# Retimed attention schedule: item slots, softmax-denominator and finish turns, output splits and up-projection weight splits

A Trainium2 kernel in raw Bass, reviewed for correctness before it was run.

## The reference

~~~python
import jax, jax.numpy as jnp
from jax import lax
import numpy as np
D_MODEL = 1024
BATCH = 1
SEQ = 1024
DEPTH = 1
CHUNK = 64
N_META = 16
BLOCK = 128
HEAD_DIM = 64
SWA_WINDOW = 128
SWA_WIN_CHUNKS = SWA_WINDOW // CHUNK
SWA_Q_HEADS = 8
SWA_KV_HEADS = 2
SWA_GROUP = SWA_Q_HEADS // SWA_KV_HEADS
SWA_WIDTH = SWA_Q_HEADS * HEAD_DIM
SWA_KV_WIDTH = SWA_KV_HEADS * HEAD_DIM
FOX_HEADS = 8
FOX_WIDTH = FOX_HEADS * HEAD_DIM
RMS_EPS = 1e-6
ATTN_SCALE = HEAD_DIM ** -0.5
NEG_INF = -1e30
IN_SPLITS = (SWA_WIDTH, SWA_KV_WIDTH, SWA_KV_WIDTH, SWA_WIDTH,
             FOX_WIDTH, FOX_WIDTH, FOX_WIDTH, FOX_WIDTH, FOX_HEADS,
             D_MODEL, D_MODEL)
D_IN = sum(IN_SPLITS)
kernel_name = "hybrid_swa_sink_fox_gated_block"
def _rmsnorm(x, g):
    x32 = x.astype(jnp.float32)
    y = x32 * lax.rsqrt(jnp.mean(x32 * x32, axis=-1, keepdims=True) + RMS_EPS)
    return (y * g.astype(jnp.float32)).astype(x.dtype)
def _alibi_slopes(n):
    return jnp.exp2(-8.0 * jnp.arange(1, n + 1, dtype=jnp.float32) / n)
def _attend_with_sinks(q, k, v, bias, sinks):
    logits = jnp.einsum('bntkgd,bnckd->bnkgtc', q, k).astype(jnp.float32) * ATTN_SCALE + bias
    sink = jnp.broadcast_to(sinks.astype(jnp.float32)[:, :, None, None], logits.shape[:-1] + (1,))
    probs = jax.nn.softmax(jnp.concatenate([logits, sink], axis=-1), axis=-1)[..., :-1]
    return jnp.einsum('bnkgtc,bnckd->bntkgd', probs.astype(v.dtype), v)
def _swa_branch(q, k, v, sinks):
    b, l = q.shape[0], q.shape[1]
    s = l - N_META
    nb = s // BLOCK
    slopes = _alibi_slopes(SWA_Q_HEADS).reshape(SWA_KV_HEADS, SWA_GROUP)
    q = q.reshape(b, l, SWA_KV_HEADS, SWA_GROUP, HEAD_DIM)
    pm = jnp.arange(N_META, dtype=jnp.float32)
    dist_mm = jnp.abs(pm[:, None] - pm[None, :])
    out_m = _attend_with_sinks(q[:, None, :N_META], k[:, None, :N_META], v[:, None, :N_META],
                               -slopes[:, :, None, None] * dist_mm, sinks)
    out_m = out_m.reshape(b, N_META, SWA_WIDTH)
    qr = q[:, N_META:].reshape(b, nb, BLOCK, SWA_KV_HEADS, SWA_GROUP, HEAD_DIM)
    def band(t):
        tr = t[:, N_META:]
        prev = jnp.pad(tr, ((0, 0), (BLOCK, 0), (0, 0), (0, 0)))[:, :s]
        bnd = jnp.concatenate([prev.reshape(b, nb, BLOCK, SWA_KV_HEADS, HEAD_DIM),
                               tr.reshape(b, nb, BLOCK, SWA_KV_HEADS, HEAD_DIM)], axis=2)
        meta = jnp.broadcast_to(t[:, None, :N_META], (b, nb, N_META, SWA_KV_HEADS, HEAD_DIM))
        return jnp.concatenate([meta, bnd], axis=2)
    kr, vr = band(k), band(v)
    a = jnp.arange(BLOCK)[:, None]
    c = jnp.arange(2 * BLOCK)[None, :]
    n = jnp.arange(nb)[:, None, None]
    ci = a // CHUNK
    cj = c // CHUNK - BLOCK // CHUNK
    band_ok = (cj <= ci) & (ci - cj < SWA_WIN_CHUNKS) & (n * BLOCK - BLOCK + c >= 0)
    band_dist = jnp.abs(a - c + BLOCK).astype(jnp.float32)
    meta_dist = (N_META + n * BLOCK + a - jnp.arange(N_META)[None, None, :]).astype(jnp.float32)
    dist = jnp.concatenate([meta_dist, jnp.broadcast_to(band_dist, (nb, BLOCK, 2 * BLOCK))], axis=-1)
    ok = jnp.concatenate([jnp.ones((nb, BLOCK, N_META), dtype=bool), band_ok], axis=-1)
    bias = jnp.where(ok[:, None, None], -slopes[None, :, :, None, None] * dist[:, None, None], NEG_INF)
    out_r = _attend_with_sinks(qr, kr, vr, bias, sinks).reshape(b, s, SWA_WIDTH)
    return jnp.concatenate([out_m, out_r], axis=1)
def _fox_branch(q, k, v, log_f):
    b, l = q.shape[0], q.shape[1]
    nblk = -(-l // BLOCK)
    lp = nblk * BLOCK
    c_key = jnp.cumsum(log_f, axis=1).transpose(0, 2, 1)
    qb = jnp.pad(q, ((0, 0), (0, lp - l), (0, 0), (0, 0))).reshape(
        b, nblk, BLOCK, FOX_HEADS, HEAD_DIM).transpose(1, 0, 2, 3, 4)
    cb = jnp.pad(c_key, ((0, 0), (0, 0), (0, lp - l))).reshape(
        b, FOX_HEADS, nblk, BLOCK).transpose(2, 0, 1, 3)
    pos = jnp.arange(lp).reshape(nblk, BLOCK)
    key_pos = jnp.arange(l)
    def block(args):
        qi, ci, pi = args
        logits = jnp.einsum('bthd,bshd->bhts', qi, k).astype(jnp.float32) * ATTN_SCALE
        logits = logits + (ci[..., :, None] - c_key[:, :, None, :])
        logits = jnp.where(pi[:, None] >= key_pos[None, :], logits, NEG_INF)
        probs = jax.nn.softmax(logits, axis=-1)
        return jnp.einsum('bhts,bshd->bthd', probs.astype(v.dtype), v)
    out = lax.map(block, (qb, cb, pos))
    return out.transpose(1, 0, 2, 3, 4).reshape(b, lp, FOX_WIDTH)[:, :l]
def setup_inputs(seed: int = 0) -> dict:
    key = jax.random.key(seed)
    ks = jax.random.split(key, 12)
    f32 = jnp.float32
    x = jax.random.normal(ks[0], (BATCH, SEQ, D_MODEL), f32)
    meta_tokens = jax.random.normal(ks[1], (N_META, D_MODEL), f32)
    g_pre = 1.0 + 0.1 * jax.random.normal(ks[2], (DEPTH, D_MODEL), f32)
    w_in = jax.random.normal(ks[3], (DEPTH, D_MODEL, D_IN), f32) * D_MODEL ** -0.5
    b_forget = 3.0 + 0.5 * jax.random.normal(ks[4], (DEPTH, FOX_HEADS), f32)
    b_gate = 0.1 * jax.random.normal(ks[5], (DEPTH, 2, D_MODEL), f32)
    sinks = 0.5 * jax.random.normal(ks[6], (DEPTH, SWA_KV_HEADS, SWA_GROUP), f32)
    w_up_swa = jax.random.normal(ks[7], (DEPTH, SWA_WIDTH, D_MODEL), f32) * SWA_WIDTH ** -0.5
    w_up_fox = jax.random.normal(ks[8], (DEPTH, FOX_WIDTH, D_MODEL), f32) * FOX_WIDTH ** -0.5
    w_out = jax.random.normal(ks[9], (DEPTH, D_MODEL, D_MODEL), f32) * D_MODEL ** -0.5
    g_post = 1.0 + 0.1 * jax.random.normal(ks[10], (DEPTH, D_MODEL), f32)
    return {"x": x, "meta_tokens": meta_tokens, "g_pre": g_pre, "w_in": w_in,
            "b_forget": b_forget, "b_gate": b_gate, "sinks": sinks,
            "w_up_swa": w_up_swa, "w_up_fox": w_up_fox, "w_out": w_out, "g_post": g_post}
def reference(x, meta_tokens, g_pre, w_in, b_forget, b_gate, sinks, w_up_swa, w_up_fox, w_out, g_post):
    b = x.shape[0]
    h = jnp.concatenate([jnp.broadcast_to(meta_tokens[None].astype(x.dtype), (b, N_META, D_MODEL)), x], axis=1)
    l = h.shape[1]
    split_idx = np.cumsum(IN_SPLITS)[:-1].tolist()
    for i in range(DEPTH):
        u = _rmsnorm(h, g_pre[i])
        qa, ka, va, za, qf, kf, vf, zf, ff, ga, gf = jnp.split(u @ w_in[i], split_idx, axis=-1)
        y_swa = _swa_branch(qa.reshape(b, l, SWA_Q_HEADS, HEAD_DIM),
                            ka.reshape(b, l, SWA_KV_HEADS, HEAD_DIM),
                            va.reshape(b, l, SWA_KV_HEADS, HEAD_DIM), sinks[i]) * jax.nn.silu(za)
        log_f = jax.nn.log_sigmoid((ff + b_forget[i]).astype(jnp.float32))
        y_fox = _fox_branch(qf.reshape(b, l, FOX_HEADS, HEAD_DIM),
                            kf.reshape(b, l, FOX_HEADS, HEAD_DIM),
                            vf.reshape(b, l, FOX_HEADS, HEAD_DIM), log_f) * jax.nn.silu(zf)
        merged = (jax.nn.sigmoid(ga + b_gate[i, 0]) * (y_swa @ w_up_swa[i])
                  + jax.nn.sigmoid(gf + b_gate[i, 1]) * (y_fox @ w_up_fox[i]))
        h = h + _rmsnorm(merged @ w_out[i], g_post[i])
    return h[:, N_META:]
_drawn_inputs = setup_inputs
def setup_inputs(seed=0):
    import zlib
    import numpy as np
    out = dict(_drawn_inputs(seed))
    spreads = {}
    factors = {}
    for name, (base, spread) in spreads.items():
        noise = np.random.default_rng([zlib.crc32(name.encode()), seed]).standard_normal(out[name].shape)
        drawn = base * np.exp(spread * noise) if base else spread * noise
        out[name] = __import__('jax').numpy.asarray(drawn.astype(out[name].dtype))
    for name, factor in factors.items():
        out[name] = (out[name] * factor).astype(out[name].dtype)
    return out
~~~

## The kernel before

This version passed the check below.

Parts that the change does not touch are left out, as marked.

~~~python
from contextlib import ExitStack
import numpy as np
import concourse.bass as bass
from concourse import mybir
F32 = mybir.dt.float32
F32R = mybir.dt.float32r
BF16 = mybir.dt.bfloat16
ALU = mybir.AluOpType
ACT = mybir.ActivationFunctionType
P = 128
D_MODEL = 1024
SEQ = 1024
N_META = 16
LENGTH = SEQ + N_META
HEAD = 64
HEADS = 8
CHUNK = 64
KT = D_MODEL // P
HK = KT // 2
NQ = SEQ // P
NK = NQ + 1
BANK = 512
EPS = 1e-6
SCALE = HEAD ** -0.5
MASK = -1e30
BIG = 3e38
PAIRS = 4
W_SWA = N_META + CHUNK + P
F_LOW = 32
A_ROWS = N_META + CHUNK
HALF = N_META + BANK
COL_QA, COL_KA, COL_VA, COL_ZA = 0, 512, 640, 768
COL_QF, COL_KF, COL_VF, COL_ZF = 1280, 1792, 2304, 2816
COL_FF, COL_GA, COL_GF = 3328, 3336, 4360
TOKENS = [(0, N_META + 2 * P)] + [(N_META + 2 * P * x, 2 * P) for x in range(1, 4)]
PLAIN = [("f", 0), ("ks", 0), ("kf", 0), ("vs", 0), ("vf", 0), ("vf", 1), ("vf", 2), ("vf", 3), ("kf", 1), ("kf", 2),
         ("kf", 3)]
FIRST_VF, LATE_KF = 4, 8
V_LOW = 32
COUPLES = ([(("qf", x), ("qf", x + 1)) for x in (0, 2)] + [(("qs", x), ("qs", x + 1)) for x in (0, 2)]
           + [(("zs", x), ("zs", x + 1)) for x in (0, 2)] + [(("zf", x), ("zf", x + 1)) for x in (0, 2)]
           + [((b, x), (b, x + 1)) for b in ("ga", "gf") for x in (0, 2, 4, 6)])
N_COUPLES = len(COUPLES)
U_RING = 4
V_RING = 4
EARLY_CHUNKS = 12
POOL_GAINS = ()
SLOTS_A = 4
FILL = 4
OPS = 7
PRODUCT_BANKS = 6
SLOTS_B = 6
MAX_BANK, MAX_RING = 6, 2
MAX_START, MAX_PER_HEAD = 13, 11
S_BANKS, MS_BANKS, Y_BANKS = (6, 7, 4, 3), (0, 5), (1, 2)
S_RING = len(S_BANKS)
PT_RING = 6
LAG = 2
PROB_RING = 3
FIRST_SLOT = 2
UNITS = (((0,), (1, 4), (2, 3)), ((0,), (1,), (2,), (3,), (4,), (5, 8), (6, 7)))
REC_UNITS = ((4, 5, 6, 7, 7), (2, 3, 3, 4, 4))
SECOND_LOADS = ((2, "load_queries", 0), (2, "load_keys", 0), (3, "load_values", 0), (6, "load_z", 0),
                (7, "load_keys", 1), (8, "load_queries", 1), (9, "load_values", 1), (9, "load_z", 1))
EARLY_UPS = 2
SPLIT_TURNS = ((1, 0, 0, 1), (2, 1, 0, 1), (2, 2, 0, 1), (3, 3, 0, 1), (4, PAIRS + 2, 0, 2), (7, 0, 1, 2), (7, 1, 1, 2),
               (8, 2, 1, 2), (8, 3, 1, 2), (9, PAIRS, 0, 2), (9, PAIRS + 1, 0, 2))
NEXT_LOADS = ((1, "load_queries", None), (2, "load_keys", None), (3, "load_values", None), (4, "load_z", None))
UP_TURNS = (2, 4, 6, 8)
UP_BANK = {(0, 0, 0): 6, (0, 0, 1): 7, (1, 0, 0): 4, (1, 0, 1): 3, (0, 1, 0): 1, (0, 1, 1): 0, (1, 1, 0): 5,
           (1, 1, 1): 2}
UP_SLOTS = 3
AGAIN_RING = 3
def steepness(hh):
    return 2.0 ** -hh
def plain_steps():
    number = {name: e for e, name in enumerate(PLAIN)}
    steps, count = [], {"chunk": 0, "group": 0, "act": 0, "dve": 0, "stage": 0, "high": 0, "plain": 0}
    def chunk(e, c):
        kind, j = PLAIN[e]
        st = dict(kind="project", name=PLAIN[e], entry=e, c=c, t0=TOKENS[c][0], w=TOKENS[c][1], k=count["chunk"])
        count["chunk"] += 1
        return st
    def drain(ch):
        st = dict(kind="drain", ch=ch)
        if ch["name"][0] in ("ks", "kf"):
            st["use"] = count["stage"]
            count["stage"] += 2
            st["high"] = count["high"]
            count["high"] += 1
        else:
            count["plain"] += 1
            st["plain"] = count["plain"]
        return st
    def values(e):
        groups = []
        for x, tiles in enumerate((range(0, 4), range(4, 8), range(8, 9))):
            who = ("act", "dve")[count["group"] % 2]
            count[who] += 1
            groups.append(dict(g=count["group"], who=who, n=count[who], tiles=list(tiles), use=count["stage"]))
            count["group"] += 1
            count["stage"] += 1
        return dict(kind="values", entry=e, name=PLAIN[e], groups=groups)
    early = {m: [] for m in range(NQ + 4)}
    for c in range(4):
        for x in range(3):
            early[3 + x if c == 0 else 4 + 2 * c + (x + 1) // 2].append((x, c))
    steps.append(dict(kind="u_square", n=0))
    last = []
    for m in range(NQ + 4):
        tile = m <= NQ
        if tile:
            steps.append(dict(kind="u_var", n=m))
        if m == 3:
            steps.append(dict(kind="u_copy", n=m - 1))
        if m + 1 <= NQ:
            steps.append(dict(kind="u_square", n=m + 1))
        if 1 <= m <= NQ + 1 and m != 3:
            steps.append(dict(kind="u_copy", n=m - 1))
        subs = [dict(kind="u_lo", n=m - 2, t=g) for g in range(2)] if 2 <= m <= NQ + 2 and m != 4 else []
        if m == 3:
            subs += [dict(kind="u_lo", n=2, t=g) for g in range(2)]
        steps += subs[:4 if m == 3 else 1]
        if tile:
            steps.append(dict(kind="u_newton", n=m))
        steps += subs[4 if m == 3 else 1:]
        now = [chunk(x, c) for x, c in early[m]]
        steps += now
        if tile:
            steps.append(dict(kind="u_norm", n=m))
        steps += [drain(x) for x in last]
        last = now
        steps += [dict(kind="split_w", entry=e) for e, turn in enumerate((1, 3, 4, 9)) if turn == m]
    steps += [drain(x) for x in last]
    sums = [("val", 0, 0), ("val", 0, 1), ("val", 0, 2), ("hi", 0), ("val", 2, 0), ("val", 2, 1), ("val", 2, 2),
            ("hi", 2), ("lo", 0), ("val", 1, 0), ("val", 1, 1), ("hi", 1), ("lo", 2), ("val", 3, 0), ("val", 3, 1),
            ("hi", 3), ("lo", 1), ("lo", 3)]
    def sum_step(n):
        for _ in range(n):
            if sums:
                x = sums.pop(0)
                steps.append(dict(kind="t_" + x[0], t=x[1], x=x[2] if x[0] == "val" else 0))
                if sums and sums[0][0] == "hi":
                    x = sums.pop(0)
                    steps.append(dict(kind="t_hi", t=x[1], x=0))
    splits = {0: [0, 1, 2], 1: [3]}
    for c in range(4):
        ch = chunk(3, c)
        steps += [dict(kind="split_w", entry=FIRST_VF + x) for x in splits.get(c, [])[:-1]]
        steps.append(ch)
        steps.append(drain(ch))
        steps += [dict(kind="split_w", entry=FIRST_VF + x) for x in splits.get(c, [])[-1:]]
        if c >= 2:
            steps.append(dict(kind="forget", t=c - 2))
        if c == 2:
            steps.append(dict(kind="meta_rows"))
    for n in range(NQ + 1):
        who = ("act", "dve")[count["group"] % 2] if n < NQ else "dve"
        count[who] += 1
        steps.append(dict(kind="tokens", n=n, g=count["group"], who=who, done=count[who], use=count["stage"]))
        count["group"] += 1
        count["stage"] += 1
        if n == 1:
            steps.append(values(3))
        if n == 2:
            count["dve"] += 1
            steps.append(dict(kind="columns", g=count["group"], who="dve", n=count["dve"]))
            count["group"] += 1
        if 1 <= n <= len(PLAIN) - LATE_KF:
            steps.append(dict(kind="split_w", entry=LATE_KF + n - 1))
        if n >= 3:
            sum_step(1)
    for e in range(LATE_KF, len(PLAIN)):
        for c in range(4):
            ch = chunk(e, c)
            steps.append(ch)
            steps.append(drain(ch))
            sum_step(1)
            if (e, c) in ((8, 2), (9, 3)):
                steps.append(dict(kind="load_couple", p=e - 8))
            if e == 9 and c == 1:
                steps.append(dict(kind="sums", p=0))
            if e == 9 and c in (2, 3):
                steps.append(dict(kind="prep", i=c - 2))
            if e == 10 and c in (1, 2):
                steps.append(dict(kind="prep", i=c + 1))
    assert not sums
    return steps, count
def products():
    out = []
    for p in range(N_COUPLES + 1):
        if p < N_COUPLES:
            out.append((p, "A11"))
        if p:
            out += [(p - 1, "S4"), (p - 1, "A22")]
        if p < N_COUPLES - 1:
            out += [(p, "S2"), (p, "S1"), (p, "A12"), (p, "S3")]
        elif p == N_COUPLES - 1:
            out += [(p, "A12"), (p, "S2"), (p, "S1"), (p, "S3")]
    return out
def maxima_steps():
    out, n = {}, 0
    for head in range(HEADS):
        start = MAX_START + MAX_PER_HEAD * head
        todo = [(t, x, c0, w, x == len(pieces_of(t)) - 1) for t in range(NQ) for x, (c0, w) in enumerate(pieces_of(t))]
        for y, (t, x, c0, w, last) in enumerate(todo):
            out.setdefault(start + y // 2, []).append(dict(head=head, t=t, x=x, c0=c0, w=w, last=last, n=n,
                                                           final=y == len(todo) - 1))
            n += 1
    return out, n
def pieces_of(t):
    n = t + 1
    k = -(-(N_META + P * n) // BANK)
    per = sorted(n // k + (1 if x < n % k else 0) for x in range(k))
    out, at = [], 0
    for x, c in enumerate(per):
        w = P * c + (N_META if x == 0 else 0)
        out.append((at, w))
        at += w
    return out
def key_tile(q, i):
    r0 = max(BANK * q, P * i - N_META if i else 0)
    w = BANK * (q + 1) - r0
    keys = min(P, r0 + w + N_META - P * i)
    shift = r0 - (P * i - N_META)
    masked = min(P - shift, w) if shift < P else 0
    return r0, w, keys, masked, shift
def unit_tiles(q, tiles):
    out, at = [], 0
    for i in tiles:
        r0, w, keys, masked, shift = key_tile(q, i)
        out.append((i, at, r0, w, keys, masked, shift))
        at += w
    assert at <= BANK
    return out
def attention_steps():
    steps = []
    def of_unit(kind, u):
        j, q, tiles = units[u]
        return dict(kind=kind, j=j, q=q, i=tiles[0], u=u, tiles=unit_tiles(q, tiles), last=tiles == UNITS[q][-1])
    def score(i):
        return item("score", i)
    def trans(i):
        return item("trans", i)
    def item(kind, i):
        return dict(kind=kind, i=i, j=i % PAIRS, t=i // PAIRS)
    ITEMS = PAIRS * NQ
    units = [(j, q, tiles) for j in range(PAIRS) for q in range(2) for tiles in UNITS[q]]
    per = len(units) // PAIRS
    spread = ITEMS
    split_ups = [(d, half) for d in range(EARLY_UPS) for half in range(2)]
    next_item, unnormed, normed, untransposed, unvalued = 0, None, None, None, None
    closing = []
    for u, (j, q, tiles) in enumerate(units):
        last = tiles == UNITS[q][-1]
        x = u % per
        steps.append(dict(kind="tile", j=j, q=q, i=tiles[0], u=u, tiles=unit_tiles(q, tiles)))
        if j + 1 < PAIRS:
            for turn, what, part in NEXT_LOADS if j else SECOND_LOADS:
                if x == turn:
                    steps.append(dict(kind=what, j=j + 1, u=u, part=part))
        if (j, x) in ((1, 5), (1, 7)):
            steps.append(dict(kind="load_up", d=(x - 5) // 2, u=u))
        untransposed, normed = normed, unnormed
        if unnormed is not None:
            steps.append(item("norm", unnormed))
            unnormed = None
        slot = u >= FIRST_SLOT and next_item < ITEMS and (u + 1 - FIRST_SLOT) * ITEMS // spread > next_item
        if slot:
            steps.append(score(next_item))
        for kind, back in (("acc", 1), ("values", LAG)):
            if u >= back:
                steps.append(of_unit(kind, u - back))
        if slot:
            steps.append(item("exp", next_item))
            unnormed = next_item
            next_item += 1
        closes = closing.pop(0)[1] if closing and closing[0][0] <= u else []
        steps += [x for x in closes if x["kind"] == "den"]
        if unvalued is not None:
            steps.append(dict(kind="pv_swa", t=unvalued))
            unvalued = None
        if untransposed is not None:
            steps.append(trans(untransposed))
            if untransposed % PAIRS == PAIRS - 1:
                unvalued = untransposed // PAIRS
        steps += [x for x in closes if x["kind"] != "den"]
        if last:
            closing.append((u + 2, [dict(kind="den", j=j, q=q)]))
            for c in range(4):
                closing.append((u + REC_UNITS[q][c], [dict(kind="rec", j=j, q=q, c=c)]))
            closing.append((u + REC_UNITS[q][4], [dict(kind="fin", j=j, q=q)]))
            merged = []
            for at, extra in closing:
                if merged and merged[-1][0] == at:
                    merged[-1][1].extend(extra)
                else:
                    merged.append((at, extra))
            closing = merged
        if j == 2 and x in UP_TURNS:
            d, half = split_ups.pop(0)
            steps.append(dict(kind="split_up", d=d, half=half))
        if j == PAIRS - 1:
            for at, part, c0, c1 in SPLIT_TURNS:
                if x == at:
                    steps.append(dict(kind="split_y", s=part, c0=c0, c1=c1))
            if x == per - 1:
                steps.append(dict(kind="split_y", s=2 * PAIRS - 1, c0=0, c1=1))
    for kind, back in (("values", 2), ("acc", 1), ("values", 1)):
        steps.append(of_unit(kind, len(units) - back))
    for _, extra in closing:
        steps += extra
    steps.append(dict(kind="split_y", s=2 * PAIRS - 1, c0=1, c1=2))
    assert not split_ups and next_item == ITEMS and unvalued is None and unnormed is None and untransposed is None and normed is None
    uses, count, splits = [], {"dve": 0, "act": 0}, 0
    for st in steps:
        if st["kind"] in ("score", "trans", "den", "pv_swa"):
            st["who"] = "dve" if st["kind"] in ("score", "pv_swa") or st["kind"] == "trans" and st["i"] % 2 else "act"
            st["ms"] = len(uses)
            count[st["who"]] += 1
            uses.append((st["who"], count[st["who"]]))
        if st["kind"] == "split_y":
            st["n"] = splits
            splits += 1
    return steps, uses, units
def merge_steps():
    order = [(0, 0, 0), (0, 0, 1), (1, 0, 0), (1, 0, 1), (0, 1, 0), (0, 1, 1), (1, 1, 0), (1, 1, 1)]
    for d in range(2, KT):
        order += [(d, b, c) for c in range(2) for b in range(2)]
    steps, pairs = [], {}
    for n, (d, b, c) in enumerate(order):
        steps.append(dict(kind="up", d=d, b=b, c=c, n=n))
        if n == 2:
            steps += [dict(kind="split_up", d=x, half=half) for x in range(EARLY_UPS, UP_SLOTS) for half in range(2)]
        if b == 1:
            pairs[d, c] = len(pairs)
            steps.append(dict(kind="merge", d=d, c=c, n=pairs[d, c]))
        if (b, c) == (1, 1) and 3 <= d + 2 < KT:
            steps += [dict(kind="split_up", d=d + 2, half=half) for half in range(2)]
        if (b, c) == (1, 0) and 2 <= d < 2 + HK:
            steps.append(dict(kind="split_out", k=d - 2))
    steps += [dict(kind="split_out", k=k) for k in range(HK, KT)]
    for n in range(NQ):
        steps.append(dict(kind="out", n=n))
    return steps, {x: n for n, x in enumerate(order)}, pairs
def build(nc, x, meta_tokens, g_pre, w_in, b_forget, b_gate, sinks, w_up_swa, w_up_fox, w_out, g_post,
          ident_in, const_in, rows_in, out):
    steps_a, count_a = plain_steps()
    prods = products()
    at = {x: i for i, x in enumerate(prods)}
    maxima, n_maxima = maxima_steps()
    steps_c, ms_uses, units = attention_steps()
    steps_d, up_number, merge_number = merge_steps()
    x_v = x.rearrange("b (n p) d -> (b n) p d", p=P)
    out_v = out.rearrange("b (n p) d -> (b n) p d", p=P)
    w_v = w_in.rearrange("o (k p) c -> p (o k) c", p=P)
    wo_v = w_out.rearrange("o (k p) c -> p (o k) c", p=P)
    wuf_v = w_up_fox.rearrange("o (k p) c -> p (o k) c", p=P)
    wus_v = w_up_swa.rearrange("o (g k p) c -> (o g) p k c", g=2, p=HEAD)
    neg_c_dram = nc.dram_tensor("neg_c_dram", (2, HEADS, LENGTH), F32).ap()
    kd = nc.dram_tensor("k_dram", (PAIRS + 1, 2, P, LENGTH), F32).ap()
    qd = nc.dram_tensor("q_dram", (PAIRS, 2, P, SEQ), F32).ap()
    qsd = nc.dram_tensor("q_swa_dram", (2, NQ, P, PAIRS, P), F32).ap()
    vd = nc.dram_tensor("v_dram", (PAIRS + 1, LENGTH, P), F32).ap()
    zd = nc.dram_tensor("z_dram", (2 * PAIRS, P, SEQ), F32).ap()
    gd = nc.dram_tensor("g_dram", (2, KT, P, SEQ), F32).ap()
    max_dram = nc.dram_tensor("max_dram", (HEADS, NQ, P), F32).ap()
    windows = nc.dram_tensor("k_windows", (2, P, NQ, W_SWA), F32).ap()
    with ExitStack() as ctx:
        def sb(name, shape, dt=F32, on=ctx):
            return on.enter_context(nc.sbuf_tensor(name, shape, dt))
        def sem(name):
            return ctx.enter_context(nc.semaphore(name))
        PS = ctx.enter_context(nc.psum_tensor("PS", [P, 8, BANK], F32))
        ident = sb("ident", [P, P])
        ones = sb("ones", [P, HEAD])
        const = sb("const", [P, 2 * P + W_SWA], BF16)
        first_alibi = sb("first_alibi", [P, W_SWA], BF16)
        half_bg = sb("half_bg", [P, 2, KT])
        stat = sb("stat", [P, 10, NQ + 1])
        sink = sb("sink", [P, HEADS])
        neg_sink = sb("neg_sink", [P, HEADS])
        bf = sb("bf", [HEADS, 1])
        neg_c_col = sb("neg_c_col", [P, NK, HEADS])
        q_scale = sb("q_scale", [P, PAIRS + 1])
        neg_max = sb("neg_max", [P, PROB_RING, 2])
        den = sb("den", [P, PROB_RING, 2])
        rec = sb("rec", [P, PROB_RING, 2])
        piece_max = sb("piece_max", [P, 3])
        neg_max_fox = sb("neg_max_fox", [P, 2, 2, NQ])
        neg_max_r = sb("neg_max_r", [P, 2, 2 * NQ], F32R)
        max_rows = sb("max_rows", [2 * NQ, 2, P])
        ph1 = ExitStack()
        uA_hi = sb("uA_hi", [P, KT, HALF], F32R, on=ph1)
        uA_lo = sb("uA_lo", [P, KT, HALF], F32R, on=ph1)
        uB2_hi = sb("uB2_hi", [P, HK, BANK], F32R, on=ph1)
        uB2_lo = sb("uB2_lo", [P, HK, BANK], F32R, on=ph1)
        early = ExitStack()
        uB1_hi = sb("uB1_hi", [P, HK, BANK], F32R, on=early)
        uB1_lo = sb("uB1_lo", [P, HK, BANK], F32R, on=early)
        f_x = sb("f_x", [HEADS, LENGTH], on=early)
        f_e = sb("f_e", [HEADS, LENGTH], on=early)
        f_ones = sb("f_ones", [HEADS, LENGTH], on=early)
        neg_c_rows = f_ones
        x_all = sb("x_all", [P, NQ + 1, D_MODEL], on=early)
        g_pre_row = sb("g_pre_row", [P, D_MODEL], on=early)
        squares = sb("squares", [P, D_MODEL], on=early)
        g_pre_one = sb("g_pre_one", [1, D_MODEL], on=early)
        early.close()
        stage_b = sb("stage_b", [P, SLOTS_B, BANK], F32R, on=ph1)
        z_tmp = sb("z_tmp", [P, 2, BANK], on=ph1)
        t_hi, t_lo, t_val = [None] * 4, [None] * 4, [None] * 4
        def token_sum(n):
            t_hi[n] = sb(f"t_hi{n}", [P, HK, BANK], F32R, on=ph1)
            t_raw = ExitStack()
            t_val[n] = sb(f"t_val{n}", [P, HK, BANK], on=t_raw)
            t_raw.close()
            t_lo[n] = sb(f"t_lo{n}", [P, HK, BANK], F32R, on=ph1)
        wv = [None] * 2
        def value_weights(x):
            once = ExitStack()
            wv[x] = sb(f"wv{x}", [P, KT, BANK], F32R, on=once)
            once.close()
        token_sum(0)
        value_weights(0)
        token_sum(1)
        token_sum(2)
        value_weights(1)
        token_sum(3)
        s_sum = sb("s_sum", [P, 4, HK, P], on=ph1)
        a_only = ExitStack()
        stage_a = sb("stage_a", [P, SLOTS_A, BANK], F32R, on=a_only)
        a_only.close()
        e1 = sb("e1", [P, 2, BANK], on=ph1)
        u2 = sb("u2", [P, BANK], on=ph1)
        u3 = sb("u3", [P, BANK], on=ph1)
        w_ops = ExitStack()
        w_plain = sb("w_plain", [P, 3, 2, KT, P], F32R, on=w_ops)
        w_forget = sb("w_forget", [P, KT, F_LOW + HEADS], F32R, on=w_ops)
        u_meta = sb("u_meta", [P, KT, V_LOW + N_META], F32R, on=w_ops)
        w_ops.close()
        ops = sb("ops", [P, OPS, 2, HK, P], F32R, on=ph1)
        raw = sb("raw", [P, 4, KT, P], on=ph1)
        v_only = ExitStack()
        v_t = sb("v_t", [P, LENGTH], on=v_only)
        v_only.close()
        max_q = sb("max_q", [P, SEQ], F32R, on=ph1)
        max_k = sb("max_k", [P, LENGTH], F32R, on=ph1)
        max_mask = sb("max_mask", [P, BANK + P], on=ph1)
        junk = sb("junk", [P, 2, BANK], BF16, on=ph1)
        ph1.close()
        ph2 = ExitStack()
        QA, QB, KA, KB, VF = [None] * 2, [None] * 2, [None] * 2, [None] * 2, [None] * 2
        def query_tiles(n):
            QA[n] = sb(f"QA{n}", [P, 2, SEQ], F32R, on=ph2)
            QB[n] = sb(f"QB{n}", [P, 2, SEQ], F32R, on=ph2)
        def key_tiles(n):
            KA[n] = sb(f"KA{n}", [P, 2, LENGTH], F32R, on=ph2)
            KB[n] = sb(f"KB{n}", [P, 2, LENGTH], F32R, on=ph2)
        key_tiles(0)
        VF[1] = sb("VF1", [P, NK, P], on=ph2)
        p_fox = sb("p_fox", [P, PT_RING, BANK], on=ph2)
        sb("gap", [P, 64], on=ph2)
        y = sb("y", [P, 2 * PAIRS, SEQ], on=ph2)
        query_tiles(0)
        v_a = sb("v_a", [P, NQ, P], on=ph2)
        v_b = sb("v_b", [P, NQ, P], on=ph2)
        VF[0] = sb("VF0", [P, NK, P], on=ph2)
        sb("gap1", [P, 384], on=ph2)
        den_row = sb("den_row", [P, BANK], on=ph2)
        query_tiles(1)
        key_tiles(1)
        acc = sb("acc", [P, 2, 2, BANK], on=ph2)
        probs = sb("probs", [P, PROB_RING, 2, W_SWA + 1], on=ph2)
        far_alibi = sb("far_alibi", [P, 2, W_SWA], on=ph2)
        far_meta = sb("far_meta", [P, NQ - 1, N_META], on=ph2)
        sb("gap2", [P, 312 - (NQ - 1) * N_META], on=ph2)
        p_t = sb("p_t", [P, 4, PAIRS, P], on=ph2)
        sb("gap5", [P, 5122], on=ph2)
        QAs = sb("QAs", [P, 2, 2, PAIRS, P], F32R, on=ph2)
        QBs = sb("QBs", [P, 2, 2, PAIRS, P], F32R, on=ph2)
        kk_s = sb("kk_s", [P, 2, NQ, W_SWA], F32R, on=ph2)
        ph2.close()
        ph3 = ExitStack()
        m_lo = sb("m_lo", [P, KT, SEQ], F32R, on=ph3)
        sb("gap3", [P, 256], on=ph3)
        before_out = ExitStack()
        y_lo = sb("y_lo", [P, 2 * PAIRS, SEQ], F32R, on=before_out)
        y_hi = sb("y_hi", [P, 2 * PAIRS, SEQ], F32R, on=before_out)
        before_out.close()
        result = sb("result", [P, 2, D_MODEL], on=ph3)
        x_again = sb("x_again", [P, AGAIN_RING, D_MODEL], on=ph3)
        g_post_row = sb("g_post_row", [P, D_MODEL], on=ph3)
        squares2 = sb("squares2", [P, BANK], on=ph3)
        sb("gap4", [P, 1536], on=ph3)
        wo_hi_late = sb("wo_hi_late", [P, HK, D_MODEL], F32R, on=ph3)
        late_raw = ExitStack()
        wo_raw_late = sb("wo_raw_late", [P, HK, D_MODEL], on=late_raw)
        late_raw.close()
        wo_lo_late = sb("wo_lo_late", [P, HK, D_MODEL], F32R, on=ph3)
# ... lines 501 to 626 left out
        def plain_slot(e):
            return (e + 1) % 3
        def w_source(slot, kind, j):
            if kind in ("qs", "zs"):
                base = COL_QA if kind == "qs" else COL_ZA
                return [(slot[:, :, g * HEAD:(g + 1) * HEAD],
                         w_v[:, :, base + (j + PAIRS * g) * HEAD:base + (j + PAIRS * g + 1) * HEAD])
                        for g in range(2)]
            if kind == "f":
                return [(slot[:, :, 0:F_LOW], w_v[:, :, COL_FF:COL_FF + F_LOW])]
            base = {"ks": COL_KA, "vs": COL_VA, "qf": COL_QF, "kf": COL_KF, "vf": COL_VF, "zf": COL_ZF,
                    "ga": COL_GA, "gf": COL_GF}[kind] + j * P
            return [(slot, w_v[:, :, base:base + P])]
        raw_count, w_target, couple_target = [0] * 4, {}, {}
        for e, (kind, j) in enumerate(PLAIN):
# ... lines 642 to 669 left out
        KS_USES = 16
# ... lines 671 to 692 left out
        VALS, TS = 10, 4
# ... lines 694 to 698 left out
        def op_source(p, name):
            if name[0] == "S":
                return s_sum[:, int(name[1]) - 1]
            slot = raw[:, 2 * (p % 2) + (0 if name[1] == "1" else 1)]
            return slot[:, 0:HK, :] if name[2] == "1" else slot[:, HK:KT, :]
        RESULT = {"A12": (0, 0), "S3": (1, 1), "S4": (0, 1), "A22": (1, 0)}
        results, fold_n, n_fold, n_sum, n_use = {}, {}, 0, 0, 0
# ... lines 706 to 735 left out
        N_USES = n_use
# ... lines 737 to 742 left out
        Q_USES = 4 * 4 * 2
        Z_USES = Q_USES + 4 * 4
# ... lines 745 to 750 left out
        PER = len(units) // PAIRS
# ... lines 752 to 764 left out
        Y_SPLITS = sum(1 for st in steps_c if st["kind"] == "split_y")
        SWA_SPLITS = 1 + max(st["n"] for st in steps_c if st["kind"] == "split_y" and st["s"] < PAIRS)
        FOX_LOADS, FIRST_LOADS = 12, 11
        MAX_LOADS, MAX_ROWS = 3, HEAD + 2
        ITEMS = PAIRS * NQ
        CONST_LOADS = 4
        ALL_CLEARED = 17
        T_ORDER = (0, 2, 1, 3)
# ... lines 773 to 777 left out
        pv_ms = {st["t"]: st["ms"] for st in steps_c if st["kind"] == "pv_swa"}
        den_ms = {2 * st["j"] + st["q"]: st["ms"] for st in steps_c if st["kind"] == "den"}
        acc_by, acc_before, acc_free, acc_total = {}, {}, {}, {"pool": 0, "dve": 0}
        for st in steps_c:
# ... lines 782 to 855 left out
        def _(sp):
# ... lines 857 to 896 left out
            def load_up(d):
                if d >= UP_SLOTS:
                    sp.wait_ge(up_done, max(up_number[d - UP_SLOTS, b, c] for b in range(2) for c in range(2)) + 1)
                cols = slice(d * P, (d + 1) * P)
                slot = up_raw[d % UP_SLOTS]
                for g in range(2):
                    sp.dma_start(slot[g * HEAD:(g + 1) * HEAD, 0:PAIRS, :],
                                 wus_v[g][:, :, cols]).then_inc(up_loaded[d % UP_SLOTS], 16)
                sp.dma_start(slot[:, PAIRS:KT, :], wuf_v[:, :, cols]).then_inc(up_loaded[d % UP_SLOTS], 16)
            def load_tanh(m):
                if m >= 4:
# ... lines 908 to 911 left out
            with nc.allow_non_contiguous_dma(reason="small constants"):
# ... lines 913 to 1045 left out
                def load_z(j, slots):
                    for slot in slots:
                        if slot < PAIRS:
                            tok = slice(2 * P * slot, 2 * P * (slot + 1))
                            sp.dma_start(y[:, 0:PAIRS, tok], zd[0:PAIRS, :, tok].rearrange("j p t -> p j t")
                                         ).then_inc(z_loaded[slot], 16)
                        else:
                            sp.dma_start(y[:, slot, :], zd[slot]).then_inc(z_loaded[slot], 16)
                stage_b_stored(sp, N_USES)
                sp.wait_ge(product_done, len(prods))
# ... lines 1056 to 1214 left out
        def _(act):
# ... lines 1216 to 1345 left out
            for st in steps_c:
# ... lines 1347 to 1360 left out
                elif kind == "exp":
# ... lines 1362 to 1367 left out
                    for g in range(2):
                        nc.scalar.activation(probs[:, b, g, :], probs[:, b, g, :], ACT.Exp, bias=neg_max[:, b, g:g + 1],
                                             scale=-1.0, accum_out=den[:, b, g:g + 1]).then_inc(swa_exp, 1)
                elif kind == "trans" and st["who"] == "act":
                    i = st["i"]
# ... lines 1373 to 1375 left out
                    nc.scalar.activation(p_t[:, :, st["j"], :], PS[:, MS_BANKS[st["ms"] % 2], :].rearrange(
                        "p (x q) -> p x q", q=P), ACT.Copy).then_inc(ms_freed["act"], 1)
                elif kind == "den":
                    f = 2 * st["j"] + st["q"]
                    if f:
# ... lines 1381 to 1434 left out
        def _(dve):
# ... lines 1436 to 1705 left out
            for st in steps_c:
# ... lines 1707 to 1731 left out
                elif kind == "norm":
                    i, b = st["i"], st["i"] % PROB_RING
                    dve.wait_ge(swa_exp, 2 * (i + 1))
                    if i >= PROB_RING:
                        dve.wait_ge(swa_normed, i - PROB_RING + 1)
                    nc.vector.reciprocal(rec[:, b, :], den[:, b, :]).then_inc(swa_rec, 1)
                elif kind == "trans" and st["who"] == "dve":
                    i = st["i"]
# ... lines 1740 to 1847 left out
        def _(pe):
# ... lines 1849 to 1991 left out
            for st in steps_c:
# ... lines 1993 to 2038 left out
                elif kind == "values":
# ... lines 2040 to 2055 left out
                    ins.then_inc(fox_valued, 1)
                elif kind == "den":
                    if (st["j"], st["q"]) == units[-1][:2]:
                        last_den = st
# ... lines 2060 to 2133 left out
_INS = ["x", "meta_tokens", "g_pre", "w_in", "b_forget", "b_gate", "sinks", "w_up_swa", "w_up_fox", "w_out",
# ... lines 2135 to 2153 left out
def kernel(**inputs):
# ... lines 2155 to 2160 left out
    for name, a in data.items():
        arrays[f"in_{name}_dram"] = a
        args.append(nc.dram_tensor(f"in_{name}_dram", a.shape, mybir.dt.from_np(a.dtype), kind="ExternalInput").ap())
    args.append(nc.dram_tensor("out_dram", (1, SEQ, D_MODEL), F32, kind="ExternalOutput").ap())
# ... lines 2165 to 2167 left out
~~~

## The change

The change moves work between the 40 units of the attention phase so that no engine stalls on a result that is only just being produced. Sliding-window items get an explicit list of units. The denominator matmul waits one unit more, and the reciprocal and finish turns shift with it. The splits of the gated outputs and of the first up-projection weights move to later or quieter turns. Buffers, arithmetic and engine programs stay as they were; only the order of the generated steps changes.

~~~diff
--- before.py
+++ after.py
@@ -56,18 +56,19 @@
 S_RING = len(S_BANKS)
 PT_RING = 6
 LAG = 2
 PROB_RING = 3
-FIRST_SLOT = 2
 UNITS = (((0,), (1, 4), (2, 3)), ((0,), (1,), (2,), (3,), (4,), (5, 8), (6, 7)))
-REC_UNITS = ((4, 5, 6, 7, 7), (2, 3, 3, 4, 4))
+DEN_UNITS = 3
+REC_UNITS = ((5, 6, 6, 7, 8), (3, 3, 4, 4, 5))
 SECOND_LOADS = ((2, "load_queries", 0), (2, "load_keys", 0), (3, "load_values", 0), (6, "load_z", 0),
                 (7, "load_keys", 1), (8, "load_queries", 1), (9, "load_values", 1), (9, "load_z", 1))
 EARLY_UPS = 2
-SPLIT_TURNS = ((1, 0, 0, 1), (2, 1, 0, 1), (2, 2, 0, 1), (3, 3, 0, 1), (4, PAIRS + 2, 0, 2), (7, 0, 1, 2), (7, 1, 1, 2),
-               (8, 2, 1, 2), (8, 3, 1, 2), (9, PAIRS, 0, 2), (9, PAIRS + 1, 0, 2))
+SPLIT_TURNS = ((2, 0, 0, 1), (2, 1, 0, 1), (3, 2, 0, 1), (3, 3, 0, 1), (6, PAIRS + 2, 0, 2), (8, 0, 1, 2), (8, 1, 1, 2),
+               (9, 2, 1, 2), (9, 3, 1, 2), (9, PAIRS, 0, 2), (9, PAIRS + 1, 0, 2))
 NEXT_LOADS = ((1, "load_queries", None), (2, "load_keys", None), (3, "load_values", None), (4, "load_z", None))
-UP_TURNS = (2, 4, 6, 8)
+UP_TURNS = ((2, 1), (2, 4), (3, 1), (3, 4))
+ITEM_UNITS = (*range(1, 5), *range(7, 35))
 UP_BANK = {(0, 0, 0): 6, (0, 0, 1): 7, (1, 0, 0): 4, (1, 0, 1): 3, (0, 1, 0): 1, (0, 1, 1): 0, (1, 1, 0): 5,
            (1, 1, 1): 2}
 UP_SLOTS = 3
 AGAIN_RING = 3
@@ -246,9 +247,8 @@
         return dict(kind=kind, i=i, j=i % PAIRS, t=i // PAIRS)
     ITEMS = PAIRS * NQ
     units = [(j, q, tiles) for j in range(PAIRS) for q in range(2) for tiles in UNITS[q]]
     per = len(units) // PAIRS
-    spread = ITEMS
     split_ups = [(d, half) for d in range(EARLY_UPS) for half in range(2)]
     next_item, unnormed, normed, untransposed, unvalued = 0, None, None, None, None
     closing = []
     for u, (j, q, tiles) in enumerate(units):
@@ -264,9 +264,9 @@
         untransposed, normed = normed, unnormed
         if unnormed is not None:
             steps.append(item("norm", unnormed))
             unnormed = None
-        slot = u >= FIRST_SLOT and next_item < ITEMS and (u + 1 - FIRST_SLOT) * ITEMS // spread > next_item
+        slot = u in ITEM_UNITS
         if slot:
             steps.append(score(next_item))
         for kind, back in (("acc", 1), ("values", LAG)):
             if u >= back:
@@ -285,9 +285,9 @@
             if untransposed % PAIRS == PAIRS - 1:
                 unvalued = untransposed // PAIRS
         steps += [x for x in closes if x["kind"] != "den"]
         if last:
-            closing.append((u + 2, [dict(kind="den", j=j, q=q)]))
+            closing.append((u + DEN_UNITS, [dict(kind="den", j=j, q=q)]))
             for c in range(4):
                 closing.append((u + REC_UNITS[q][c], [dict(kind="rec", j=j, q=q, c=c)]))
             closing.append((u + REC_UNITS[q][4], [dict(kind="fin", j=j, q=q)]))
             merged = []
@@ -296,9 +296,9 @@
                     merged[-1][1].extend(extra)
                 else:
                     merged.append((at, extra))
             closing = merged
-        if j == 2 and x in UP_TURNS:
+        if (j, x) in UP_TURNS:
             d, half = split_ups.pop(0)
             steps.append(dict(kind="split_up", d=d, half=half))
         if j == PAIRS - 1:
             for at, part, c0, c1 in SPLIT_TURNS:
~~~

## The check

The check is the build for the chip, then a run in the instruction-level simulator with its race detector on. The run must end, and the outputs must be finite and agree with the reference within bounds. The ways it can end:

A. it passes
B. a data race: two accesses to the same memory (SBUF, PSUM or DRAM) that nothing orders, a PSUM bank conflict among them
C. a semaphore race: a wait that different increments can meet, or an increment or clear that is not ordered with a wait and can change what the wait sees
D. deadlock or hang: instructions wait on each other for ever, whether the build finds the cycle, the simulator stops, or the run times out
E. NaN or inf turns up in an output or on the way
F. wrong values: finite, but they differ from the reference by more than the check allows
G. a read of memory that was never written or still holds another tile's data, or an access out of bounds
H. the build refuses the kernel: no space, an operand or instruction that the hardware rules do not allow, or a check of the builder such as low-precision accumulation
I. the chip stops the program with an error

## The review, before the run

Only the order of `steps_c` changes. The main question is whether any step now waits on one that comes later in the list. Most engine bodies are left out, so some conclusions rest on the step order alone.

**Items.** `ITEM_UNITS` holds 4 + 28 = 32 units, equal to `ITEMS`. An item scored in unit u is normalised in u+1 and transposed in u+2; a full group is multiplied by V in u+3. The last item is scored at 34 and its `pv_swa` falls at 37, so the closing assert holds. In the gap, item 3 goes 4, 5, 6, 7 and item 4 starts at 7.

**Item rings.** `probs` has three slots, and item i+3 is scored no earlier than u+3, after the transpose at u+2. `p_t` is safe in list order, because `pv_swa` is emitted before the next group's first `trans` in the same unit.

**Closing queue.** One entry is popped per unit, so the queue must stay sorted.
- For q=0 (last unit 10j+2), `den` is at 10j+5, the reciprocals at 10j+7, +8, +8 and +9, and `fin` at 10j+10.
- For q=1 (last unit 10j+9), `den` and two reciprocals are at 10j+12, two more at +13, and `fin` at +14.
- At the q=1 append only the `fin` of 10j+10 remains, so the order is kept. At the next q=0 append 13 and 14 remain, before 15.

**`den_row`.** It has one buffer. Each `den` follows the previous `fin`: 12 after 10, 15 after 14, 42 after 40.

**Y banks.** A finish at 10j precedes the values at 10j+2 that could reuse its bank. A finish at 10j+4 precedes those at 10j+5. The margin is one unit, but the order is right.

**`acc`.** q=0 reuses its slot from 10j+1, after `den` at 10j-5. q=1 reuses it from 10j+5, after `den` at 10j+2. The last accumulation of each group still precedes its `den`.

**MS banks.** The uses remain 32 + 32 + 8 + 8 = 80, renumbered in list order. The last is still `den(3,1)`, number 79, in bank 5. The early up products keep their bank assumptions.

**Splits.** There are still 13, and `SWA_SPLITS` stays 9.
- First-half SWA rows are split at 32 and 33, after `pv_swa` of t=3 at 21 and after pair 2's last score tile at 29.
- Second halves are split at 38 and 39, after `pv_swa` of t=7 at 37.
- `PAIRS + 2` is split at 36, after `fin(2,1)` at 34.
- By the allocation order, `y_lo` lies over `y`. `y_hi` lies over `QA0`, `QB0`, `v_a`, `v_b`, `VF0` and `den_row`. The moved turns follow the last uses of those buffers in list order.

**Least trusted place.** `fin(3,0)` was at 32+7 = 39, just before the split of row 7, half 0, under `if x == per - 1`. It is now at 40, outside the loop, so that split precedes its producer in the list. This is the one forward dependence found.

If one in-order engine runs both steps, it waits for itself and hangs; without a wait, it splits an unfinished `y`. If the split runs elsewhere, the wait simply lasts longer. The final DVE work before `fin(3,0)` is at most the last accumulation, which needs the unit-39 exponentials. Those come earlier in the list, so no cycle follows.

The finish presumably reads PSUM. The Trainium skill's page "PSUM — Partial Sum Buffer" states that GpSimd cannot reach PSUM, so a split on GpSimd would be on another engine. The splits begin at x=2 and 3, while DVE still has items and reciprocals. That suggests a less busy engine, but the hidden code does not confirm it.

**Weight splits.** Four `UP_TURNS` match the four entries of `split_ups`. All occur after `load_up` at (1,5) and (1,7), and before the merge phase.

**Names and numerics.** The visible uses of `FIRST_SLOT` and `spread` are gone. Arithmetic, shapes and dtypes are unchanged.

A 0.69, B 0.04, C 0.02, D 0.16, E 0.01, F 0.04, G 0.02, H 0.02, I 0.00

Forecast: A.

## The result

The version deadlocked.

~~~text
DeadlockException: Deadlock detected!
simulate(): machine quiescent with 19 timeline(s) still parked — deadlock:
  core 0 I-1273: parked on SemWait { wait: SyncWait { sync_type: semaphore, id: 217, ant_name: Some("up_hi_ready"), wait_mode: sem_ge_imm, wait_value: Some(5), wait_reg: None }, receive_overhead_ns: 35 }
  core 0 I-1275: parked on DeviceAcquire { device: Engine { engine: Pool, component: WAIT_STAGE }, role: OTHER, parts: DeviceParts { mask: 65535, mode: 0 } }
  core 0 I-1277: parked on DeviceAcquire { device: Engine { engine: Pool, component: WAIT_STAGE }, role: OTHER, parts: DeviceParts { mask: 65535, mode: 0 } }
  core 0 I-1279: parked on DeviceAcquire { device: Engine { engine: Pool, component: WAIT_STAGE }, role: OTHER, parts: DeviceParts { mask: 65535, mode: 0 } }
  core 0 I-1281: parked on DeviceAcquire { device: Engine { engine: Pool, component: WAIT_STAGE }, role: OTHER, parts: DeviceParts { mask: 65535, mode: 0 } }
  core 0 I-1283: parked on DeviceAcquire { device: Engine { engine: Pool, component: WAIT_STAGE }, role: OTHER, parts: DeviceParts { mask: 65535, mode: 0 } }
  core 0 I-1285: parked on DeviceAcquire { device: Engine { engine: Pool, component: WAIT_STAGE }, role: OTHER, parts: DeviceParts { mask: 65535, mode: 0 } }
  core 0 I-1287: parked on DeviceAcquire { device: Engine { engine: Pool, component: WAIT_STAGE }, role: OTHER, parts: DeviceParts { mask: 65535, mode: 0 } }
  core 0 I-1289: parked on DeviceAcquire { device: Engine { engine: Pool, component: WAIT_STAGE }, role: OTHER, parts: DeviceParts { mask: 65535, mode: 0 } }
  core 0 I-1297: parked on DeviceAcquire { device: Engine { engine: Pool, component: ISSUE_QUEUE }, role: OTHER, parts: DeviceParts { mask: 65535, mode: 0 } }
  core 0 I-2781: parked on SemWait { wait: SyncWait { sync_type: semaphore, id: 211, ant_name: Some("fox_y"), wait_mode: sem_ge_imm, wait_value: Some(7), wait_reg: None }, receive_overhead_ns: 8 }
  core 0 I-2783: parked on DeviceAcquire { device: Engine { engine: Activation, component: WAIT_STAGE }, role: OTHER, parts: DeviceParts { mask: 65535, mode: 0 } }
  core 0 I-4770: parked on SemWait { wait: SyncWait { sync_type: semaphore, id: 212, ant_name: Some("y_hi_ready"), wait_mode: sem_ge_imm, wait_value: Some(12), wait_reg: None }, receive_overhead_ns: 7 }
  core 0 I-4772: parked on DeviceAcquire { device: Engine { engine: DVE, component: WAIT_STAGE }, role: OTHER, parts: DeviceParts { mask: 65535, mode: 0 } }
  core 0 I-655: parked on SemWait { wait: SyncWait { sync_type: s
~~~

## The repair

A later version passed the same check. Against the failing version:

~~~diff
--- before.py
+++ after.py
@@ -53,19 +53,19 @@
 MAX_BANK, MAX_RING = 6, 2
 MAX_START, MAX_PER_HEAD = 13, 11
 S_BANKS, MS_BANKS, Y_BANKS = (6, 7, 4, 3), (0, 5), (1, 2)
 S_RING = len(S_BANKS)
 PT_RING = 6
 LAG = 2
 PROB_RING = 3
 UNITS = (((0,), (1, 4), (2, 3)), ((0,), (1,), (2,), (3,), (4,), (5, 8), (6, 7)))
 DEN_UNITS = 3
-REC_UNITS = ((5, 6, 6, 7, 8), (3, 3, 4, 4, 5))
+REC_UNITS = ((5, 6, 6, 7, 7), (3, 3, 4, 4, 5))
 SECOND_LOADS = ((2, "load_queries", 0), (2, "load_keys", 0), (3, "load_values", 0), (6, "load_z", 0),
                 (7, "load_keys", 1), (8, "load_queries", 1), (9, "load_values", 1), (9, "load_z", 1))
 EARLY_UPS = 2
 SPLIT_TURNS = ((2, 0, 0, 1), (2, 1, 0, 1), (3, 2, 0, 1), (3, 3, 0, 1), (6, PAIRS + 2, 0, 2), (8, 0, 1, 2), (8, 1, 1, 2),
                (9, 2, 1, 2), (9, 3, 1, 2), (9, PAIRS, 0, 2), (9, PAIRS + 1, 0, 2))
 NEXT_LOADS = ((1, "load_queries", None), (2, "load_keys", None), (3, "load_values", None), (4, "load_z", None))
 UP_TURNS = ((2, 1), (2, 4), (3, 1), (3, 4))
 ITEM_UNITS = (*range(1, 5), *range(7, 35))
 UP_BANK = {(0, 0, 0): 6, (0, 0, 1): 7, (1, 0, 0): 4, (1, 0, 1): 3, (0, 1, 0): 1, (0, 1, 1): 0, (1, 1, 0): 5,
~~~

## Why

The fault is the last number of the first tuple in `REC_UNITS = ((5, 6, 6, 7, 8), (3, 3, 4, 4, 5))`. It sets how many units after the last unit of a q=0 group its `fin` step is placed.

**List order.** There are 40 units, ten per pair. For pair 3, q=0 the last unit is 30+2 = 32.
- The fourth `rec` falls at 32+7 = 39, the last unit of the loop.
- `fin(3,0)` falls at 32+8 = 40. No unit 40 exists, so it is added after the loop by `for _, extra in closing:`.
- In unit 39 (x = 9, `x == per - 1`) the loop appends `split_y` with `s=2 * PAIRS - 1, c0=0, c1=1`. This is row 7, first half, whose data `fin(3,0)` finishes.

So the split stands ahead of its producer. Before the change the number was 7. The finish came at 39, and the `closes` are appended earlier in the loop body than the splits.

**The message.**
- Activation is parked on `fox_y` at 7. With one count per finish in order 2j+q, the seventh is `fin(3,0)`. Row 7 first half is the first split that needs it; `PAIRS + 2` needs only the sixth.
- DVE is parked on `y_hi_ready` at 12. The splits of `SPLIT_TURNS` number 11 (n = 0 to 10), so row 7 first half is n = 11, and its high part is the twelfth count. DVE has reached the same split and waits for Activation's part.
- Pool is parked on `up_hi_ready` at 5. With one count per half, four are made in the attention steps; the fifth is in `merge_steps`. This fits an Activation product that lies behind its block, and it places Pool beyond the attention list.

In code order, Activation and DVE both stand at the unit-39 split, and `fin(3,0)` follows it. If DVE runs the finish, Activation waits for DVE's later step while DVE waits for Activation's present one: a cycle of two engines. If Activation runs it, Activation waits for its own later step. The printed lines do not show which. Pool is unlikely, since it is already past the attention steps.

**The repair.** It changes one number, 8 back to 7. `fin(3,0)` merges with the fourth `rec` in the entry for unit 39 and is emitted before the split. The producer is ahead of the consumer again, so this is a cure and not a silencing. The repaired version passed with `DEN_UNITS = 3`, the new `ITEM_UNITS`, `UP_TURNS` and `SPLIT_TURNS`, and the q=1 finish at 5 all kept, so these together do not hang once the number is 7. The q=1 finish at 39+5 = 44 is harmless because the second half of row 7 is split after all the remaining closing steps.

**Not settled.** The bodies of `fin` and `split_y` are left out, and the tool text is cut off, so the engine of `fin` and the states of the other parked timelines are inferred or unknown. Moving the row 7 split behind the closing steps instead would also put producer before consumer; not run.

## On a chip

It should hang on a chip too: the page "Debugging Trainium Hangs" lists an unsatisfiable set of semaphore waits as a cause of kernel hangs, and the TensorE page says the ScalarE and VectorE queues are strict FIFO, so no later finish can overtake the blocked wait. This rests on those pages and the simulator's parked waits; not run on a chip.

## The review in hindsight

The review named the cause exactly: `fin(3,0)` moved to 40, so that "split precedes its producer in the list". It even gave the outcome for one in-order engine, and then forecast A.

The step that went wrong is "If the split runs elsewhere, the wait simply lasts longer", with "so no cycle follows". It assumed that a split is one step on one engine, and that DVE's last work before the finish "is at most the last accumulation". The split itself was not counted as work that DVE must pass. The run shows Activation and DVE both parked at it. The guess of "a less busy engine" rested on the turn numbers and on the work DVE has at those turns; the review admits that the hidden code does not confirm it, and the bodies that would have decided it are left out.

Two visible things pointed the other way. The code has both `y_hi` and `y_lo`, so a split makes two results that may sit on two engines. And the generator keeps producer before split for the other half of the row: the `c0=1, c1=2` split is appended after `for _, extra in closing:`. The earlier value 7 kept the same order for the first half. Breaking that order deserved a higher chance than 0.16.

## What to carry to other kernels

When a table of turn offsets is edited, add each offset to the last trip of the loop that uses it and see which steps fall past the loop's end, then compare them with consumers that are placed by a fixed condition inside the loop. If every engine walks the same step list in order, a consumer listed ahead of its producer can deadlock even when the wait is on another engine, because the producer's engine may own part of the consumer step. Count each parked wait's value back to a step number; here 7 and 12 both led to the same split.
